# A change to a kernel

A Trainium2 kernel in raw Bass. Each change is traced through the code before it is run; then its result is given, and at the end why.

## The inputs

From the reference program:

~~~python
D_MODEL = 1024
BATCH = 1
SEQ = 512
DEPTH = 2
DEC_BATCH = 8
DEC_SEQ = 1
PAST_LEN = 1024
PAGE_SIZE = 128
N_PAGES = PAST_LEN // PAGE_SIZE
RG_WIDTH = D_MODEL
RG_BLOCKS = 8
RG_BLOCK_W = RG_WIDTH // RG_BLOCKS
RG_CONV_W = 4
RG_C = 8.0
GLA_HEADS = 4
GLA_DK = D_MODEL // (2 * GLA_HEADS)
GLA_DV = D_MODEL // GLA_HEADS
GLA_RANK = 16
GLA_TAU = 16.0
GLA_CHUNK = 64
NSA_HEADS = 16
NSA_KV_HEADS = 4
NSA_HPG = NSA_HEADS // NSA_KV_HEADS
NSA_DH = D_MODEL // NSA_HEADS
CMP_BLOCK = 32
CMP_STRIDE = 16
CMP_RATIO = CMP_BLOCK // CMP_STRIDE
SEL_BLOCK = 64
TOP_N = 16
WINDOW = 512
NSA_Q_BLOCK = 64
D_FF = ((8 * D_MODEL + 3 * 256 - 1) // (3 * 256)) * 256
KV_W = 2 * NSA_KV_HEADS * NSA_DH
IN_SIZES = (RG_WIDTH, RG_WIDTH,
            GLA_HEADS * GLA_DK, GLA_HEADS * GLA_DK, GLA_HEADS * GLA_DV, GLA_HEADS * GLA_DV, GLA_RANK,
            NSA_HEADS * NSA_DH, KV_W, KV_W, KV_W, 3 * NSA_HEADS,
            3 * D_MODEL)
D_IN = sum(IN_SIZES)
EPS = 1e-6
NEG = -1e30
~~~

The reference program's inputs, by name, type and shape:

~~~text
x_prompt: float32 [1, 512, 1024]
x_sample: float32 [8, 1, 1024]
cache_cmp_kv: float32 [2, 80, 128, 2, 4, 64]
cache_slc_kv: float32 [2, 80, 128, 2, 4, 64]
cache_win_kv: float32 [2, 8, 512, 2, 4, 64]
state_gla: float32 [2, 8, 4, 128, 256]
state_rglru: float32 [2, 8, 1024]
state_conv: float32 [2, 8, 3, 1024]
page_table: int32 [8, 8]
norm_mix_g: float32 [2, 1024]
w_in: float32 [2, 1024, 10816]
rg_conv_w: float32 [2, 4, 1024]
rg_conv_b: float32 [2, 1024]
rg_w_a: float32 [2, 8, 128, 128]
rg_b_a: float32 [2, 1024]
rg_w_x: float32 [2, 8, 128, 128]
rg_b_x: float32 [2, 1024]
rg_lambda: float32 [2, 1024]
gla_w_a: float32 [2, 16, 512]
gla_b_a: float32 [2, 512]
gla_norm_g: float32 [2, 256]
nsa_q_norm_g: float32 [2, 64]
nsa_k_norm_g: float32 [2, 3, 64]
nsa_phi_k: float32 [2, 32, 64, 64]
nsa_phi_v: float32 [2, 32, 64, 64]
nsa_cmp_pe: float32 [2, 2, 32, 64]
w_rg_out: float32 [2, 1024, 1024]
w_gla_out: float32 [2, 1024, 1024]
w_nsa_out: float32 [2, 1024, 1024]
w_out: float32 [2, 1024, 1024]
norm_ffn_g: float32 [2, 1024]
w_ffn_gate: float32 [2, 1024, 2816]
w_ffn_up: float32 [2, 1024, 2816]
w_ffn_down: float32 [2, 2816, 1024]
~~~

## The kernel

This version passes the check below. Parts that the changes do not touch are left out, as marked.

~~~python
import numpy as np
import concourse.bass as bass
from concourse import mybir
F32 = mybir.dt.float32
U8 = mybir.dt.uint8
I32 = mybir.dt.int32
U32 = mybir.dt.uint32
ALU = mybir.AluOpType
ACT = mybir.ActivationFunctionType
AX = mybir.AxisListType
P = 128
DM, T, NB, L = 1024, 512, 8, 2
TA = T + NB
KT = DM // P
NT = T // P
# ... lines 16 to 34 left out
PR = {"mix": 0, "ffn": 8, "cw": 16, "cb": 48, "ba": 56, "bx": 64, "lam": 72, "gba": 80, "gno": 84, "qn": 86, "kn": 87}
# ... lines 36 to 86 left out
        self.eng, self.sem, self.count = eng, sem, count
# ... lines 88 to 91 left out
    def wait(self, n=None):
# ... lines 93 to 96 left out
def slabs_of_layer():
# ... lines 98 to 119 left out
    for br, t in enumerate(("w_rg_out", "w_gla_out", "w_nsa_out")):
        for hf in range(2):
            add(f"mg{hf}{br}", "w_in", 0, KT, IN["merge"] + br * DM + 512 * hf, 512)
            add(f"mo{hf}{br}", t, 0, KT, 512 * hf, 512)
    for hf in range(2):
        add(f"wo{hf}", "w_out", 0, KT, 512 * hf, 512)
    marks.append(len(s))
    for c in range((FT + 3) // 4):
        w = min(512, FF - 512 * c)
        add(f"fg{c}", "w_ffn_gate", 0, KT, 512 * c, w)
        add(f"fu{c}", "w_ffn_up", 0, KT, 512 * c, w)
    for hf in range(2):
        for r in range(0, FT, 8):
            add(f"fd{hf}{r}", "w_ffn_down", r, min(8, FT - r), 512 * hf, 512)
    marks.append(len(s))
    return s, marks
def tiles_of_layer():
# ... lines 137 to 139 left out
    t += [(("gv", i, tt), "act") for i in range(2) for tt in range(NT + 1)]
    t += [(("gr", i), "act") for i in range(KT)]
    t += [(("gate", tt), "act") for tt in range(NT + 1)]
    t += [(("cmp", tt), "act") for tt in range(NT + 1)]
    t += [(("nq", i), "dve") for i in range(KT)]
    t += [((n, tt), "dve") for n in ("slc", "win") for tt in range(NT + 1)]
    for br in range(3):
# ... lines 147 to 153 stand in the diff
    return t
NSLOT = 3
def build(nc, A, O, C):
    sems = {}
    def sem(name):
        if name not in sems:
            sems[name] = nc.alloc_semaphore(name)
        return sems[name]
# ... lines 162 to 165 left out
    xT, hT, oaT, obT, ocT = (sb(n, [P, KT, TA]) for n in ("xT", "hT", "oaT", "obT", "ocT"))
# ... lines 167 to 176 left out
    rstd = sb("rstd", [P, 2, 8])
    ARENA = 15728
    arena = sb("arena", [P, ARENA])
    pair = [nc.alloc_psum_tensor(f"pair{i}", [P, 2, 512], F32) for i in range(4)]
    bank = [pair[i // 2][:, i % 2, :] for i in range(8)]
    gate_rows = nc.dram_tensor("gate_rows", [NB, 3 * NH], F32, kind="Internal").ap()
    cmp_rows = nc.dram_tensor("cmp_rows", [2, P, 2 * NB * NCS], F32, kind="Internal").ap()
    HA = TA // 2
    def both(i):
        return pair[i][:, :, 0:HA]
    def two(ap):
        return ap.rearrange("p (a b) -> p a b", a=2)
# ... lines 189 to 192 left out
    class Space:
        def __init__(self, flat):
            self.flat, self.at, self.end = flat, 0, flat.shape[1]
        def take(self, *dims):
            n = int(np.prod(dims))
            assert self.at + n <= self.end, (self.at, n, self.end)
            v = self.flat[:, self.at:self.at + n]
            self.at += n
            if len(dims) == 2:
                v = v.rearrange("p (a b) -> p a b", a=dims[0])
            if len(dims) == 3:
                v = v.rearrange("p (a b c) -> p a b c", a=dims[0], b=dims[1])
            if len(dims) == 4:
                v = v.rearrange("p (a b c d) -> p a b c d", a=dims[0], b=dims[1], c=dims[2])
            return v
    def flat(t):
        return t[:, :, :].rearrange("p a b -> p (a b)")
# ... lines 210 to 214 left out
    def pieces(name):
        return 4 if name.startswith("mo") and name.endswith("2") else 2 * KT if name.startswith("nq") else 1
    def slab_view(name):
        _, _, rt, _, w = SLABS[name]
        i = names.index(name)
        return ring[:, i % NSLOT, 0:rt * w].rearrange("p (k n) -> p k n", k=rt)
    def slab_ready(name):
        i = names.index(name)
        return sem(f"slab_in{i % NSLOT}"), 16 * sum(pieces(n) for n in names[i % NSLOT:i + 1:NSLOT])
    def slab_used(name):
        n, d = name.rstrip("0123456789"), name[len(name.rstrip("0123456789")):]
        if n in ("mg", "mo"):
            key = (n, int(d[0]), int(d[1]), 1)
        elif n == "gv":
            key = (n, int(d), NT)
        elif n in ("gate", "slc", "win", "cmp"):
# ... lines 231 to 236 stand in the diff
            key = (n, min(2 * int(d) + 1, FT // 2 - 1))
        else:
            key = (n, min(4 * int(d or 0) + 3, FT - 1))
        return sem("proj_done"), TI[key] + 1
    def load_slab(eng, name, l):
        t, r0, rt, c0, w = SLABS[name]
        i = names.index(name)
# ... lines 244 to 266 left out
    def proj_pair(key):
        return key[1] % 4 if key[0] == "fd" else TI[key] % 2
    def wait_proj_bank(pe, key):
        i = TI[key] - 2
        if key[0] == "fd":
            i = TI[("fd", 0)] - 1 if key[1] < 4 else TI[key] - 4
        if i < 0:
            return
        for e in ("act", "dve"):
            if key[0] == "fd" or TILES[i][1] == e:
                pe.wait_ge(sem(f"proj_read_{e}"), sum(1 for _, x in TILES[:i + 1] if x == e))
    def wait_proj(eng, key):
        eng.wait_ge(sem("proj_done"), TI[key] + 1)
    def proj_T(pe, key, lhs, rhs, nk=KT, m=P, made=None):
        wait_proj_bank(pe, key)
        o = proj_pair(key)
        for half in range(2):
            for k in range(nk):
                if made and half == 0:
                    pe.wait_ge(sem(made), k + 1)
                last = pe.matmul(pair[o][0:m, half, 0:HA], lhs(k), rhs[:, k, half * HA:(half + 1) * HA],
                                 start=(k == 0), stop=(k == nk - 1))
        last.then_inc(sem("proj_done"), 1)
    def proj_rows(pe, key, tt, slab, w):
        wait_proj_bank(pe, key)
        big = pair[proj_pair(key)][:, 0, :]
# ... lines 293 to 299 left out
                last = pe.matmul(big[0:rows, 0:w], hT[:, k, tt * P:tt * P + rows], slab[:, k, 0:w],
                                 start=(k == 0), stop=(k == KT - 1))
        last.then_inc(sem("proj_done"), 1)
    def quarters(key, tt, dst):
        big = pair[proj_pair(key)][:, 0, :]
        if tt < NT:
# ... lines 306 to 326 stand in the diff
    def nth_product(q, prod):
        return 7 * q + ORDER.index(prod)
    def step_bank(q, prod):
# ... lines 330 to 339 stand in the diff
        m, j, kh = int(name[1]) - 1, int(name[2]) - 1, half_tiles(q)
        col = 2 * P * (STEPS[q][-1] % 2) + m * P
        return slab_view(step_slab(q))[:, kh * j:kh * j + kh, col:col + P]
    def input_block(x, name):
        j, n, kh = int(name[1]) - 1, int(name[2]) - 1, x.shape[1] // 2
        return x[:, kh * j:kh * j + kh, n * HA:(n + 1) * HA]
    def wait_product(eng, q, prod):
        if prod == "P4":
            wait_proj(eng, STEPS[q])
        else:
            eng.wait_ge(sem("st_product"), 6 * q + ORDER.index(prod) + 1)
    def product(pe, q, prod, wsum, inputs, made=None):
        n, a, b = nth_product(q, prod), LEFT[prod], RIGHT[prod]
        x, xsum = inputs[set_of(q)]
        if n >= 8:
            q0, prod0 = (n - 8) // 7, ORDER[(n - 8) % 7]
            if prod0 == "P1":
                pe.wait_ge(sem("st_kept"), q0 + 1)
            else:
                pe.wait_ge(*sums_done(q0, LAST_READ[prod0]))
        if a[0] == "S":
            pe.wait_ge(sem("st_weights"), 4 * q + MADE_W[a])
            a = wsum(q, a)
# ... lines 363 to 369 stand in the diff
        kh = half_tiles(q)
        for k in range(kh):
            if made:
                pe.wait_ge(*normed(made, "h", k + 1))
            last = pe.matmul(step_bank(q, prod), a[:, k, :], b[:, k, :], start=(k == 0), stop=(k == kh - 1))
        last.then_inc(sem("proj_done" if prod == "P4" else "st_product"), 1)
    def weight_sums(dve, q, wsum):
        s_, v = slab_ready(step_slab(q))
        dve.wait_ge(s_, v)
        if q >= 2:
            wait_product(dve, q - 2, "P7")
        done = sem("st_weights")
        dve.tensor_tensor(wsum(q, "S1"), weight_block(q, "A21"), weight_block(q, "A22"), ALU.add).then_inc(done, 1)
        dve.tensor_tensor(wsum(q, "S3"), weight_block(q, "A11"), weight_block(q, "A21"), ALU.subtract).then_inc(done, 1)
        dve.wait_ge(done, 4 * q + MADE_W["S1"])
# ... lines 385 to 393 stand in the diff
        dve.wait_ge(done, n + MADE_X["T1"])
# ... lines 395 to 400 stand in the diff
    def quarters_of(t):
        return {"11": t[:, 0, 0:HA], "12": t[:, 0, HA:TA], "21": t[:, 1, 0:HA], "22": t[:, 1, HA:TA]}
    def add_product(dve, q, name, dst, a, prod, op=ALU.add, made=None):
        wait_product(dve, q, prod)
        if made:
            dve.wait_ge(*sums_done(q, made))
        dve.tensor_tensor(dst, a, step_bank(q, prod), op).then_inc(sem("st_sums"), 1)
    def stored_sums(dve, q, t):
        c_ = quarters_of(t)
        dve.wait_ge(sem("st_kept"), q + 1)
        add_product(dve, q, "U2", c_["21"], c_["11"], "P6")
        add_product(dve, q, "C11", c_["11"], c_["11"], "P2")
        add_product(dve, q, "U5", c_["22"], c_["21"], "P5", made="U2")
# ... lines 414 to 416 left out
        add_product(dve, q, "C21", c_["21"], c_["21"], "P4", ALU.subtract, made="U3")
        dve.wait_ge(*sums_done(q, "C21"))
    def added_sums(dve, q, t, u1, u2, u5):
        c_, done = quarters_of(t), sem("st_sums")
        dve.wait_ge(sem("st_kept"), q + 1)
        dve.tensor_tensor(c_["11"], c_["11"], u1, ALU.add).then_inc(done, 1)
        add_product(dve, q, "U2", u2, u1, "P6")
        add_product(dve, q, "C11", c_["11"], c_["11"], "P2", made="X11")
        add_product(dve, q, "U5", u5, u2, "P5", made="U2")
        add_product(dve, q, "C12", c_["12"], c_["12"], "P3", made="U5")
        dve.wait_ge(*sums_done(q, "C12"))
        dve.tensor_tensor(c_["12"], c_["12"], u5, ALU.add).then_inc(done, 1)
        add_product(dve, q, "C22", c_["22"], c_["22"], "P7")
        add_product(dve, q, "U3", u2, u2, "P7")
        dve.wait_ge(*sums_done(q, "C22"))
        dve.tensor_tensor(c_["22"], c_["22"], u5, ALU.add).then_inc(done, 1)
        dve.wait_ge(*sums_done(q, "U3"))
        dve.tensor_tensor(c_["21"], c_["21"], u2, ALU.add).then_inc(done, 1)
        add_product(dve, q, "C21", c_["21"], c_["21"], "P4", ALU.subtract, made="X21")
    def keep_first(act, q, dst):
        wait_product(act, q, "P1")
        act.activation(dst, step_bank(q, "P1"), ACT.Copy).then_inc(sem("st_kept"), 1)
    def open_slab(pe, name):
        s, v = slab_ready(name)
        pe.wait_ge(s, v)
        return slab_view(name)
    def bc(ap, n):
        return ap.unsqueeze(len(ap.shape)).to_broadcast(list(ap.shape) + [n])
    def rep(ap, n):
        return ap.unsqueeze(1).to_broadcast([ap.shape[0], n, ap.shape[1]])
    xr = arena[:, 0:5 * DM].rearrange("p (t n) -> p t n", t=5)
    lmask_in = arena[:, 5 * DM:6 * DM].bitcast(I32)
    pg_in = arena[:, 6 * DM:6 * DM + NB // 2 + NB * NPG].bitcast(I32)
    page_rows = NB // 2
    with nc.Block() as block:
        @block.sync
        def _(sp):
# ... lines 454 to 456 left out
            for ct in range(NB // 2):
                for b2 in range(2):
                    src = A["page_table"][2 * ct + b2].unsqueeze(1).to_broadcast([NPG, 8]).unsqueeze(2)
                    sp.dma_start(pg_in[b2 * 64:b2 * 64 + 64, ct:ct + 1], src,
                                 allow_slow_non_contiguous=True).then_inc(sem("pages_in"), 16)
            sp.dma_start(pg_in[:, NB // 2:], A["page_table"].rearrange("(a b) t -> a (b t)", a=1)
                         .to_broadcast([P, NB * NPG])).then_inc(sem("pages_in"), 16)
# ... lines 464 to 475 left out
        @block.vector
        def _(dve):
            for k in range(KT):
                dve.wait_ge(sem("io_turned"), k + 1)
                dve.tensor_copy(xT[:, k, 0:T], bank[k % 4][:, :])
                dve.tensor_copy(xT[:, k, T:TA], bank[4 + k % 4][:, 0:NB]).then_inc(sem("io_copied"), 1)
# ... lines 482 to 487 stand in the diff
    def norm_pe(pe, tag, ms):
        pe.wait_ge(*normed(tag, "sum", KT - 1))
        for tt, n in TOKENS:
            last = pe.matmul(bank[6][0:n, tt:tt + 1], ms[:, tt * P:tt * P + n], ones[:, 0:1], start=True, stop=True)
        last.then_inc(sem("norm_sum"), 1)
# ... lines 493 to 499 stand in the diff
        if k >= 2:
            act.wait_ge(*normed(tag, "sum", max(k - 2, 1)))
        act.activation(tag_sq[tag][k % 2], xT[:, k, :], ACT.Square).then_inc(sem("norm_sq"), 1)
    def add_square(dve, tag, k, ms):
        dve.wait_ge(*normed(tag, "sq", k + 1))
        if k >= 2:
            dve.wait_ge(*normed(tag, "sum", k - 1))
        dve.tensor_tensor(ms, tag_sq[tag][0] if k == 1 else ms, tag_sq[tag][k % 2], ALU.add
                          ).then_inc(sem("norm_sum"), 1)
# ... lines 509 to 511 left out
    def norm_root(act, tag):
        act.wait_ge(*normed(tag, "ms", 1))
        for ap in token_columns(rstd[:, 0, :]):
# ... lines 515 to 518 left out
    def norm_mean(dve, own, tag):
        dve.wait_ge(*normed(tag, "sum", KT))
        m, b = token_columns(rstd[:, 0, :]), token_columns(bank[6])
        own.tick(dve.tensor_scalar(m[0], b[0], 1.0 / DM, EPS, ALU.mult, ALU.add))
        own.wait()
        dve.tensor_scalar(m[1], b[1], 1.0 / DM, EPS, ALU.mult, ALU.add).then_inc(sem("norm_ms"), 1)
    def norm_dve(dve, own, tag, gain):
        dve.wait_ge(*normed(tag, "rt", 2))
        m, r = token_columns(rstd[:, 0, :]), token_columns(rstd[:, 1, :])
# ... lines 528 to 534 stand in the diff
    tag_sq = {}
    OCF, OBF = flat(ocT), flat(obT)
    with nc.Fori(0, L) as l:
        for cnt in own_counts.values():
            cnt[0] = 0
        sp0 = Space(arena[:, :])
        prow = sp0.take(P)
# ... lines 542 to 550 left out
        tag_sq["mix"] = [sp0.take(TA) for _ in range(2)]
# ... lines 552 to 554 left out
        AC, VB = ocT, obT
# ... lines 556 to 562 left out
        with nc.Block() as block:
            @block.sync
            def _(sp):
# ... lines 566 to 569 left out
                rows(PR["mix"], as_rows(A["norm_mix_g"][l]))
                rows(PR["ffn"], as_rows(A["norm_ffn_g"][l]))
# ... lines 572 to 585 left out
                for r in range(2):
                    sp.dma_start(kgain[:, r, :], A["nsa_k_norm_g"][l][r + 1].unsqueeze(0).to_broadcast([P, DH])
# ... lines 588 to 596 left out
            def _(pe):
                norm_pe(pe, "mix", ms0)
# ... lines 599 to 604 left out
                spread_roots_pe(pe, "mix")
                def gates(n):
# ... lines 607 to 612 left out
                    for j in range(2):
                        for half in range(2):
                            last = pe.matmul(pair[2 + j][:, half, 0:HA], gw[:, j, n, :],
                                             XC[n % 2][:, half * HA:(half + 1) * HA], start=True, stop=True)
                    last.then_inc(sem("rg_gate"), 1)
                for nm in ("rgx", "rgy"):
                    for i in range(2):
                        w = open_slab(pe, f"{nm}{i}")
                        for m in range(4):
                            n = 4 * i + m
                            proj_T(pe, (nm, n), lambda k: w[:, k, m * P:(m + 1) * P], hT,
# ... lines 624 to 628 left out
                ga, gk = open_slab(pe, "ga"), open_slab(pe, "gk")
                proj_T(pe, ("ga", 0), lambda k: ga[:, k, :], hT, m=RANK)
# ... lines 631 to 634 left out
                proj_T(pe, ("gk", 0), lambda k: gk[:, k, 0:P], hT)
            @block.scalar
            def _(act):
# ... lines 638 to 640 left out
                for k in range(KT):
                    square_tile(act, "mix", k)
                norm_root(act, "mix")
# ... lines 644 to 647 left out
                def evac_x(n):
# ... lines 649 to 651 left out
                    act.activation(two(XP[n % 2][:, 3:3 + TA]), both(proj_pair(("rgx", n))),
                                   ACT.Copy).then_inc(sem("proj_read_act"), 1)
                def gate_tanh(n):
# ... lines 655 to 658 left out
                    for j, (dst, b) in enumerate(((TR, 4), (TX, 5))):
                        act.activation(two(dst[n % 2]), both(2 + j), ACT.Tanh, scale=0.5,
# ... lines 661 to 671 left out
                def gelu(n):
                    wait_proj(act, ("rgy", n))
                    act.activation(two(oaT[:, n, :]), both(proj_pair(("rgy", n))),
# ... lines 675 to 688 left out
            def _(dve):
                own = Own(dve, sem("dve_own"), own_counts["dve"])
                for k in range(1, KT):
                    add_square(dve, "mix", k, ms0)
                norm_mean(dve, own, "mix")
# ... lines 694 to 698 left out
                norm_dve(dve, own, "mix", "mix")
                dve.wait_ge(sem("sp_ln"), 1)
                own(dve.tensor_scalar(pk[:, 3, :], pk[:, 1, :], 1.0, 1.0, ALU.add, ALU.subtract))
# ... lines 702 to 746 left out
                for n in range(KT):
# ... lines 748 to 755 left out
                    dve.tensor_tensor(oaT[:, n, :], oaT[:, n, :], XC[1], ALU.mult).then_inc(sem("rg_states"), 1)
                    dve.wait_ge(sem("rg_states"), n + 1)
        sp1 = Space(arena[:, :])
# ... lines 759 to 761 left out
        keep1 = sp1.at
# ... lines 763 to 771 left out
        oc1 = Space(OCF)
        NZ = oc1.take(GH * TA)
        oc1.at = 0
# ... lines 775 to 786 left out
        with nc.Block() as block:
# ... lines 788 to 798 left out
            def _(pe):
                w = open_slab(pe, "gk")
                for m in range(1, 4):
                    proj_T(pe, ("gk", m), lambda k: w[:, k, m * P:(m + 1) * P], hT)
                pe.wait_ge(sem("proj_read_act"), 2 * KT + 1)
                pe.wait_ge(sem("kc_in"), 16)
                for h in range(GH):
                    if h >= 2:
                        pe.wait_ge(sem("gl_z"), h - 1)
                    for half in range(2):
                        last = pe.matmul(pair[2 + h % 2][:, half, 0:HA], gwa[0:RANK, h * DK:(h + 1) * DK],
                                         GA[0:RANK, half * HA:(half + 1) * HA], start=True, stop=True)
                    last.then_inc(sem("gl_zp"), 1)
                w = open_slab(pe, "gq")
                for m in range(4):
                    proj_T(pe, ("gq", m), lambda k: w[:, k, m * P:(m + 1) * P], hT)
                for i in range(2):
                    w = open_slab(pe, f"gv{i}")
# ... lines 817 to 820 left out
                def gate_steps(m):
                    key = ("gr", m)
                    if m % 4 == 0:
                        gr[0] = open_slab(pe, f"gr{m // 4}")
# ... lines 825 to 827 left out
                    for half in range(2):
                        for k in range(KT):
                            last = pe.matmul(pair[proj_pair(key)][:, half, 0:HA], gr[0][:, k, m % 4 * P:(m % 4 + 1) * P],
                                             hT[:, k, half * HA:(half + 1) * HA], start=(k == 0), stop=(k == KT - 1))
# ... lines 832 to 834 left out
                def scores(h, i):
# ... lines 836 to 843 left out
                    for c_ in range(NT):
                        cs = slice(c_ * P, (c_ + 1) * P)
                        last = pe.matmul(bank[4 + v % 2][:, cs], kk[:, cs], qq[:, cs], start=True, stop=True)
                    last.then_inc(sem("gl_a"), 1)
                def turn_keys(h):
                    pe.wait_ge(sem("gl_kk"), h + 1)
                    for c_ in range(NT):
                        cs = slice(c_ * P, (c_ + 1) * P)
# ... lines 852 to 861 left out
                def outputs(h):
# ... lines 863 to 865 left out
                    for vh in range(2):
                        for c_ in range(NT):
                            cs = slice(c_ * P, (c_ + 1) * P)
# ... lines 869 to 883 left out
                def spread_roots(h):
                    pe.wait_ge(sem("gl_oms"), 2 * h + 2)
                    for c_ in range(NT):
                        last = pe.matmul(bank[7][:, c_ * P:(c_ + 1) * P],
                                         RS[:, 1, c_:c_ + 1].to_broadcast([P, P]), ident, start=True, stop=True)
# ... lines 889 to 912 left out
            def _(act):
                own = Own(act, sem("act_own"), own_counts["act"])
                def evac(key, dst, fn=ACT.Copy, scale=1.0):
                    wait_proj(act, key)
                    act.activation(two(dst), both(proj_pair(key)), fn, scale=scale).then_inc(sem("proj_read_act"), 1)
                wait_proj(act, ("ga", 0))
                act.activation(two(GA[0:RANK, :]), both(proj_pair(("ga", 0)))[0:RANK], ACT.Copy
# ... lines 920 to 941 left out
                def output_gate(m):
                    evac(("gr", m), obT[:, m, :])
# ... lines 944 to 958 left out
                def root_and_gate(h):
# ... lines 960 to 962 left out
                    o = obT[:, 2 * h:2 * h + 2, :]
# ... lines 964 to 987 left out
            def _(dve):
# ... lines 989 to 991 left out
                for ct in range(NB // 2):
                    own(dve.scalar_tensor_tensor(gather[:, 4 * ct:4 * ct + 4], pg_rows[:, ct:ct + 1].to_broadcast([P, 4]),
# ... lines 994 to 1000 left out
                for h in range(GH):
                    dve.wait_ge(sem("gl_zp"), h + 1)
                    dve.tensor_scalar(two(GB[:, h, :]), both(2 + h % 2), par[:, PR["gba"] + h:PR["gba"] + h + 1],
# ... lines 1004 to 1007 left out
                own(dve.scalar_tensor_tensor(GB, GB, 0.0, nz, ALU.min, ALU.subtract))
# ... lines 1009 to 1020 left out
                def diff(h, i):
                    u, half = h * NLV + i, LEVELS[i]
                    b, d = halves(GB[:, h, 0:T], half), halves(W[u % 2], half)
                    mid = b[:, :, 0, half - 1:half].to_broadcast([P, T // (2 * half), half])
                    own.tick(dve.tensor_tensor(d[:, :, 1, :], b[:, :, 1, :], mid, ALU.subtract))
                    dve.tensor_tensor(d[:, :, 0, :], mid, b[:, :, 0, :], ALU.subtract).then_inc(sem("gl_d"), 1)
# ... lines 1027 to 1045 left out
                def decay_logs(h):
                    b = chunks(GB[:, h, 0:T])
                    dve.tensor_tensor(chunks(KK), b[:, :, P - 1:P].to_broadcast([P, NT, P]), b,
                                      ALU.subtract).then_inc(sem("gl_ek"), 1)
# ... lines 1050 to 1122 left out
        sp2.at = keep1
# ... lines 1124 to 1251 left out
        P1 = [sp3.take(512) for _ in range(2)]
# ... lines 1253 to 1495 left out
        sp4.at = keep3
# ... lines 1497 to 1510 left out
        with nc.Block() as block:
# ... lines 1512 to 1515 left out
            def _(pe):
# ... lines 1517 to 1527 left out
                def sums(q):
# ... lines 1529 to 1555 left out
            def _(act):
                own = Own(act, sem("act_own"), own_counts["act"])
                def square(q):
                    act.wait_ge(sem("proj_read_dve"), sum(1 for k, e in TILES[:TI[chain[q]] + 1] if e == "dve"))
# ... lines 1560 to 1601 left out
            def _(dve):
                own = Own(dve, sem("dve_own"), own_counts["dve"])
                own(dve.tensor_scalar(qg, c("qsl"), par[:, PR["qn"]:PR["qn"] + 1], DH ** -0.5, ALU.mult, ALU.mult))
                def evac(q):
                    wait_proj(dve, chain[q])
                    src = pair[proj_pair(chain[q])]
                    if q >= KT:
# ... lines 1609 to 1615 left out
                        last.then_inc(sem("proj_read_dve"), 1)
                    else:
                        dve.tensor_copy(two(NQ[:, chain[q][1], :]), src[:, :, 0:HA]).then_inc(sem("proj_read_dve"), 1)
# ... lines 1619 to 1655 left out
        sp5.at = keep4
# ... lines 1657 to 1669 left out
        def before(size, g):
# ... lines 1671 to 1688 left out
        with nc.Block() as block:
# ... lines 1690 to 1695 left out
            def _(pe):
                def scores(g):
                    i, gp, br, pp = groups[g]
                    n = (i + 1) * P
                    for u in range(n_units(groups[g])):
                        a = u % 2
                        rows = slice(a * DH, (a + 1) * DH)
                        if g:
                            pe.wait_ge(sem("sa_read"), before(n_units, g - 1) + min(u + 1, n_units(groups[g - 1])))
# ... lines 1705 to 1713 left out
                def turn(g, half):
                    i, gp, br, pp = groups[g]
                    packed = n_turns(groups[g]) == 1
                    for a in range(2):
# ... lines 1718 to 1729 left out
                        pe.wait_ge(sem("sa_p"), before(n_soft, g) + u + 1)
                        at = half * (i + 1) if packed else 0
# ... lines 1732 to 1736 left out
                def values(g):
# ... lines 1738 to 1740 left out
                    for name in ("sa_pt_act", "sa_pt_dve"):
                        pe.wait_ge(sem(name), before(n_turns, g + 1))
# ... lines 1743 to 1772 left out
            def _(act):
                def exps(g, u):
                    s, st = SC[:, g % NSL], stat[:, g % NSL]
                    n = (groups[g][0] + 1) * P
                    act.wait_ge(sem("sa_read"), before(n_units, g) + u + 1)
                    act.activation(s[:, u, 0:n], s[:, u, 0:n], ACT.Exp, bias=st[:, u:u + 1], scale=-1.0,
                                   accum_out=st[:, 4 + u:5 + u]).then_inc(sem("sa_e"), 1)
                def comp_exps(g):
                    s = SC[:, g % NSL, 0, 0:2 * P]
                    act.wait_ge(sem("sa_read"), before(n_units, g + 1))
                    act.activation(s, s, ACT.Exp, scale=-1.0).then_inc(sem("sa_e"), 1)
                def copy(g, half):
# ... lines 1785 to 1787 left out
                    act.wait_ge(sem("sa_t_act"), before(n_turns, g) + half + 1)
# ... lines 1789 to 1811 left out
            def _(dve):
                own = Own(dve, sem("dve_own"), own_counts["dve"])
                nsl, dist, dcmp, mcmp = c("nsl"), c("dist"), c("dcmp"), c("mcmp")
                def slot_free(g):
                    if g >= NSL:
                        for name in ("sa_t_act", "sa_t_dve"):
                            dve.wait_ge(sem(name), before(n_turns, g - NSL + 1))
                def biased(g, u):
# ... lines 1820 to 1822 left out
                    dve.wait_ge(sem("sa_s"), before(n_units, g) + u + 1)
# ... lines 1824 to 1829 left out
                def comp_biased(g):
# ... lines 1831 to 1833 left out
                    dve.wait_ge(sem("sa_s"), before(n_units, g) + 2)
                    d = dcmp[:, i * NCP:(i + 1) * NCP].unsqueeze(1).unsqueeze(1).to_broadcast([P, 2, HPG, NCP])
                    dve.tensor_tensor(s.rearrange("p (a h n) -> p a h n", a=2, h=HPG),
                                      pair[0][:, :, 0:P].rearrange("p a (h n) -> p a h n", h=HPG), d, ALU.add
                                      ).then_inc(sem("sa_read"), 1)
                    dve.wait_ge(sem("sa_read"), before(n_units, g) + 1)
                    own(dve.tensor_tensor(heads8(s), heads8(s), bc(nsl[:, 8 * gp:8 * gp + 8], NCP), ALU.mult))
                    own(dve.reduce_max(st[:, 0:8], heads8(s), AX.X))
                    dve.tensor_tensor(heads8(s), bc(st[:, 0:8], NCP), heads8(s), ALU.subtract).then_inc(sem("sa_read"), 1)
                def comp_scale(g):
# ... lines 1844 to 1846 left out
                    dve.wait_ge(sem("sa_e"), before(n_exps, g) + 1)
# ... lines 1848 to 1856 left out
                def roots(g):
                    st = stat[:, g % NSL]
                    dve.wait_ge(sem("sa_e"), before(n_exps, g) + 4)
                    dve.reciprocal(st[:, 4:8], st[:, 4:8]).then_inc(sem("sa_r"), 1)
                def copy(g, half):
# ... lines 1862 to 1864 left out
                    dve.wait_ge(sem("sa_t_dve"), before(n_turns, g) + half + 1)
# ... lines 1866 to 1899 left out
        sp6 = Space(arena[:, :])
# ... lines 1901 to 1933 left out
        def wait_slot(eng, n):
            if NUR <= n < NKU + NUR:
                eng.wait_ge(sem("ku_turned"), 2 * (n - NUR) + 2)
            elif n >= NKU + NUR:
# ... lines 1938 to 1948 left out
        with nc.Block() as block:
            @block.sync
            def _(sp):
                for n in range(NKU + NVU):
# ... lines 1953 to 1960 left out
                    elif n < NKU:
# ... lines 1962 to 1987 left out
            def _(pe):
                def compressed_scores():
                    pe.wait_ge(sem("kc_in"), 48)
                    for u in range(2):
                        for gp in range(2):
                            for j in range(4):
                                rows = slice(32 * j, 32 * j + 32)
                                pe.matmul(bank[3][rows, 64:64 + NCS], QBD[:, 4 * u + j, gp, :], KC6[:, gp, 4 * u + j, :],
                                          start=(u == 0 and gp == 0), stop=(u == 1 and gp == 1))
                    for u in range(2):
                        for gp in range(2):
                            for j in range(4):
                                rows = slice(32 * j, 32 * j + 32)
# ... lines 2001 to 2069 left out
                for bp in range(NB // 2):
                    u = bp // 2
                    quads = [slice(32 * (2 * bp % 4 + e), 32 * (2 * bp % 4 + e) + 32) for e in range(2)]
# ... lines 2073 to 2114 left out
            def _(dve):
# ... lines 2116 to 2209 left out
                own(dve.tensor_tensor(OALL.rearrange("p (u g d) -> p u g d", u=2, g=G),
                                      pair[0][:, :, 0:256].rearrange("p u (g d) -> p u g d", g=G),
# ... lines 2212 to 2220 left out
        weights_space = Space(arena[:, ARENA - 8 * 4 * P:])
        WSUM = {(i, x): weights_space.take(4, P) for i in range(2) for x in ("S1", "S2", "S3", "S4")}
        def wsum(q, name):
            return WSUM[q % 2, name][:, 0:half_tiles(q), :]
        inputs = {}
        sp7 = Space(arena[:, 0:ARENA - 8 * 4 * P])
        MG = sp7.take(KT, TA)
        inputs["hm"] = input_tiles(hT, sp7)
        gate_space = Space(sp7.flat[:, sp7.at:])
        inputs["oa"] = input_tiles(oaT, sp7)
        inputs["ob"] = input_tiles(obT, Space(flat(oaT)))
# ... lines 2232 to 2241 stand in the diff
        ob5 = Space(flat(obT))
        inputs["f0"] = input_tiles(FA[:, 0:8, :], ob5)
        inputs["f8"] = input_tiles(FA[:, 8:16, :], Space(flat(ocT)))
        inputs["f16"] = input_tiles(FA[:, 16:FT, :], Space(flat(oaT)))
        KEPT = [ob5.take(HA) for _ in range(3)]
        def dve_reads(key):
            return sum(1 for _, e in TILES[:TI[key] + 1] if e == "dve")
        def act_reads(key):
            return sum(1 for _, e in TILES[:TI[key] + 1] if e == "act")
        with nc.Block() as block:
            @block.sync
            def _(sp):
                loads_of_phase(sp, 4, l)
            @block.tensor
            def _(pe):
                for q in range(len(MERGE_STEPS)):
# ... lines 2258 to 2269 stand in the diff
                for q, (n, hf, br, i) in enumerate(MERGE_STEPS):
                    if q >= 2 and (n == "mo" or br):
                        act.wait_ge(sem("proj_read_dve"), dve_reads(MERGE_STEPS[q - 1 - (n == "mo")]))
                    gate = MGATE if br else MG[:, 4 * hf + 2 * i:4 * hf + 2 * i + 2, :]
                    keep_first(act, q, gate[:, 0, 0:HA] if n == "mg" else TMP[:, 0, 0:HA])
# ... lines 2275 to 2283 stand in the diff
                input_sums(dve, "hm", inputs)
# ... lines 2285 to 2292 stand in the diff
                    merged = MG[:, 4 * hf + 2 * i:4 * hf + 2 * i + 2, :]
                    gate = MGATE if br else merged
                    stored_sums(dve, q, gate if n == "mg" else TMP)
                    if n == "mo":
                        dve.wait_ge(sem("proj_read_act"), act_reads(("mg", hf, br, i)))
                        if br == 0:
                            dve.tensor_tensor(merged, merged, TMP, ALU.mult).then_inc(sem("proj_read_dve"), 1)
                        else:
# ... lines 2301 to 2313 stand in the diff
                loads_of_phase(sp, 5, l)
# ... lines 2315 to 2324 stand in the diff
                        if n == "fd":
                            pe.wait_ge(sem("proj_read_dve"), dve_reads(("fu", min(k[1] // 2 + 4, FT // 2) - 1)))
                        product(pe, q, "P1", wsum, inputs)
                    for prod in ORDER[1:]:
                        product(pe, q, prod, wsum, inputs)
# ... lines 2330 to 2336 stand in the diff
                            act.wait_ge(sem("proj_read_dve"), dve_reads(("fu", k[0] - 1)))
                        keep_first(act, q, GATE[:, 0, 0:HA])
                        act.wait_ge(*sums_done(q, "C21"))
                        act.activation(GATE, GATE, ACT.Silu).then_inc(sem("proj_read_act"), 1)
                    elif n == "fu":
                        keep_first(act, q, FA[:, 2 * k[0], 0:HA])
                    else:
                        act.wait_ge(*sums_done(q - 1, "U2" if q > NTH["fd", 0, 0, 0] else "C21"))
                        keep_first(act, q, KEPT[0])
            @block.vector
# ... lines 2347 to 2357 stand in the diff
                    if n == "fg":
                        stored_sums(dve, q, GATE)
                    elif n == "fu":
                        i, up = k[0], FA[:, 2 * k[0]:2 * k[0] + 2, :]
                        stored_sums(dve, q, up)
                        dve.wait_ge(sem("proj_read_act"), act_reads(("fg", i)))
                        dve.tensor_tensor(up, up, GATE, ALU.mult).then_inc(sem("proj_read_dve"), 1)
                        if i in (3, 7, FT // 2 - 1):
                            dve.wait_ge(sem("proj_read_dve"), dve_reads(("fu", i)))
                            input_sums(dve, {3: "f0", 7: "f8"}.get(i, "f16"), inputs)
                    else:
                        j = 4 * k[0] + 2 * k[2]
                        added_sums(dve, q, xT[:, j:j + 2, :], *KEPT)
# ... lines 2371 to 2379 left out
    yr = arena[:, 0:5 * DM].rearrange("p (t n) -> p t n", t=5)
    y_turned, y_copied, y_out = sem("io_turned"), sem("io_copied"), sem("io_moved")
    with nc.Block() as block:
        @block.tensor
        def _(pe):
            for tt in range(NT + 1):
# ... lines 2386 to 2388 left out
                for k in range(KT):
                    last = pe.transpose(bank[2 * (tt % 4) + k // 4][0:n, (k % 4) * P:(k % 4 + 1) * P],
                                        xT[:, k, tt * P:tt * P + n], ident)
                last.then_inc(y_turned, 1)
        @block.vector
        def _(dve):
            for tt in range(NT + 1):
                n = P if tt < NT else NB
                dve.wait_ge(y_turned, tt + 1)
                dve.tensor_copy(yr[0:n, tt, :].rearrange("p (a b) -> p a b", a=2), pair[tt % 4][0:n, :, :]
# ... lines 2399 to 2416 left out
def kernel(**inputs):
# ... lines 2418 to 2424 left out
    for name, a in [(n, inputs[n]) for n in _INS] + [("con", con), ("lmask", lmask)]:
# ... lines 2426 to 2430 left out
        outs[name] = nc.dram_tensor(f"out_{name}_dram", shape, _mybir.dt.from_np(_np.dtype("float32")),
                                    kind="ExternalOutput").ap()
# ... lines 2433 to 2435 left out
~~~

## The check

Each version is built for the chip and then run in the instruction-level simulator with its race detector on. The run must end, and the outputs must be finite and agree with the reference within bounds. A version can fail by a data race, a semaphore race, a deadlock, NaN or inf, wrong values, a read of memory that it has not written, or a refusal by the build. The simulator fills memory that was never written with NaN and refuses most reads of bytes that still belong to an earlier tile.

## Change 1, to the kernel above

~~~diff
--- before.py
+++ after.py
@@ -147,7 +147,7 @@
         for hf in range(2):
             for i in range(2):
                 t += [(("mg", hf, br, i), "act"), (("mo", hf, br, i), "dve")]
-    t += [(("wo", i), "dve") for i in range(KT)]
+    t += [(("wo", hf, i), "sums") for hf in range(2) for i in range(2)]
     for i in range(FT // 2):
         t += [(("fg", i), "act"), (("fu", i), "dve")]
     t += [(("fd", hf, r, i), "dve") for hf in range(2) for r in range(0, FT, 8) for i in range(2)]
@@ -231,6 +231,8 @@
             key = (n, NT)
         elif n == "ga":
             key = (n, 0)
+        elif n == "wo":
+            key = (n, int(d), 1)
         elif n == "fd":
             key = (n, int(d[0]), int(d[1:]), 1)
         elif n in ("fg", "fu"):
@@ -306,21 +308,24 @@
             return [(dst, big)]
         return [(dst[:, j * P:(j + 1) * P], big[32 * j:32 * j + NB, 0:P]) for j in range(4)]
     MERGE_STEPS = [(n, hf, br, i) for br in range(3) for hf in range(2) for i in range(2) for n in ("mg", "mo")]
+    WO_STEPS = [("wo", hf, i) for hf in range(2) for i in range(2)]
     FFN_STEPS = [(n, i) for i in range(FT // 2) for n in ("fg", "fu")]
     DOWN_STEPS = [("fd", hf, r, i) for hf in range(2) for r in range(0, FT, 8) for i in range(2)]
-    STEPS = MERGE_STEPS + FFN_STEPS + DOWN_STEPS
+    STEPS = MERGE_STEPS + WO_STEPS + FFN_STEPS + DOWN_STEPS
+    N_WO, N_FFN = len(MERGE_STEPS), len(MERGE_STEPS) + len(WO_STEPS)
     NTH = {key: q for q, key in enumerate(STEPS)}
-    SETS = ["hm", "oa", "ob", "oc", "hf", "f0", "f8", "f16"]
+    SETS = ["hm", "oa", "ob", "oc", "wo", "hf", "f0", "f8", "f16"]
     ORDER = ("P1", "P2", "P5", "P6", "P3", "P7", "P4")
     LEFT = {"P1": "A11", "P2": "A12", "P3": "S4", "P4": "A22", "P5": "S1", "P6": "S2", "P7": "S3"}
     RIGHT = {"P1": "B11", "P2": "B21", "P3": "B22", "P4": "T4", "P5": "T1", "P6": "T2", "P7": "T3"}
     MADE_W = {"S1": 1, "S3": 2, "S2": 3, "S4": 4}
     MADE_X = {"T3": 1, "T1": 2, "T2": 3, "T4": 4}
+    MADE_MERGED = {"T1": 1, "T3": 5, "T2": 6, "T4": 7}
     STORED = ("U2", "C11", "U5", "C12", "C22", "U3", "C21")
     ADDED = ("X11", "U2", "C11", "U5", "C12", "X12", "C22", "U3", "X22", "X21", "C21")
     LAST_READ = {"P2": "C11", "P5": "U5", "P6": "U2", "P3": "C12", "P7": "U3", "P4": "C21"}
     def sums_of(q):
-        return ADDED if STEPS[q][0] == "fd" else STORED
+        return ADDED if STEPS[q][0] in ("fd", "wo") else STORED
     SUMS_BEFORE = [sum(len(sums_of(x)) for x in range(q)) for q in range(len(STEPS))]
     def sums_done(q, name):
         return sem("st_sums"), SUMS_BEFORE[q] + sums_of(q).index(name) + 1
@@ -330,10 +335,12 @@
         return bank[nth_product(q, prod) % 8][:, 0:HA]
     def step_slab(q):
         n, *k = STEPS[q]
+        if n == "wo":
+            return f"wo{k[0]}"
         return f"{n}{k[0] // 2}" if n in ("fg", "fu") else f"{n}{k[0]}{k[1]}"
     def set_of(q):
         n, *k = STEPS[q]
-        return {"mg": "hm", "fg": "hf", "fu": "hf"}.get(n) or (("oa", "ob", "oc")[k[1]] if n == "mo" else f"f{k[1]}")
+        return {"mg": "hm", "fg": "hf", "fu": "hf", "wo": "wo"}.get(n) or (("oa", "ob", "oc")[k[1]] if n == "mo" else f"f{k[1]}")
     def half_tiles(q):
         return min(8, FT - STEPS[q][2]) // 2 if STEPS[q][0] == "fd" else 4
     def weight_block(q, name):
@@ -363,7 +370,7 @@
         else:
             a = weight_block(q, a)
         if b[0] == "T":
-            pe.wait_ge(sem("st_inputs"), 4 * SETS.index(set_of(q)) + MADE_X[b])
+            pe.wait_ge(*input_made(set_of(q), b))
             b = xsum[b]
         else:
             b = input_block(x, b)
@@ -385,9 +392,13 @@
         dve.tensor_tensor(wsum(q, "S2"), wsum(q, "S1"), weight_block(q, "A11"), ALU.subtract).then_inc(done, 1)
         dve.wait_ge(done, 4 * q + MADE_W["S2"])
         dve.tensor_tensor(wsum(q, "S4"), weight_block(q, "A12"), wsum(q, "S2"), ALU.subtract).then_inc(done, 1)
+    def input_made(name, t):
+        at = SETS.index(name)
+        before = 4 * at + (MADE_MERGED["T4"] - 4 if at > SETS.index("wo") else 0)
+        return sem("st_inputs"), before + (MADE_MERGED if name == "wo" else MADE_X)[t]
     def input_sums(dve, name, inputs):
         x, xsum = inputs[name]
-        n, done = 4 * SETS.index(name), sem("st_inputs")
+        n, done = input_made(name, "T3")[1] - 1, sem("st_inputs")
         dve.tensor_tensor(xsum["T3"], input_block(x, "B22"), input_block(x, "B12"), ALU.subtract).then_inc(done, 1)
         dve.wait_ge(done, n + MADE_X["T3"])
         dve.tensor_tensor(xsum["T1"], input_block(x, "B12"), input_block(x, "B11"), ALU.subtract).then_inc(done, 1)
@@ -395,6 +406,22 @@
         dve.tensor_tensor(xsum["T2"], input_block(x, "B22"), xsum["T1"], ALU.subtract).then_inc(done, 1)
         dve.wait_ge(done, n + MADE_X["T2"])
         dve.tensor_tensor(xsum["T4"], xsum["T2"], input_block(x, "B21"), ALU.subtract).then_inc(done, 1)
+    def merged_first(dve, inputs):
+        x, xsum = inputs["wo"]
+        dve.tensor_tensor(xsum["T1"], input_block(x, "B12"), input_block(x, "B11"), ALU.subtract
+                          ).then_inc(sem("st_inputs"), 1)
+    def merged_second(dve, i, inputs):
+        x, xsum = inputs["wo"]
+        done, n = input_made("wo", "T1")
+        ks = slice(2 * i, 2 * i + 2)
+        dve.wait_ge(done, n)
+        dve.tensor_tensor(xsum["T3"][:, ks, :], input_block(x, "B22")[:, ks, :], input_block(x, "B12")[:, ks, :],
+                          ALU.subtract).then_inc(done, 1)
+        dve.tensor_tensor(xsum["T2"][:, ks, :], input_block(x, "B22")[:, ks, :], xsum["T1"][:, ks, :],
+                          ALU.subtract).then_inc(done, 1)
+        dve.wait_ge(done, n + 3 * i + 2)
+        dve.tensor_tensor(xsum["T4"][:, ks, :], xsum["T2"][:, ks, :], input_block(x, "B21")[:, ks, :],
+                          ALU.subtract).then_inc(done, 1)
     def input_tiles(x, space):
         kh = x.shape[1] // 2
         return x, {"T1": input_block(x, "B12"), **{t: space.take(kh, HA) for t in ("T3", "T2", "T4")}}
@@ -482,6 +509,7 @@
             dve.tensor_copy(lmask[:, :], lmask_in)
             dve.wait_ge(sem("pages_in"), 16 * (NB + 1))
             dve.tensor_copy(pg_rows[:, :], pg_in)
+    ROOT_PAIR = {"mix": 2, "ffn": 0}
     PER_NORM = {"sum": KT + 1, "sq": KT, "ms": 2, "rt": 2, "h": KT}
     def normed(tag, what, n):
         return sem(f"norm_{what}"), n + (PER_NORM[what] if tag == "ffn" else 0)
@@ -493,7 +521,7 @@
     def spread_roots_pe(pe, tag):
         pe.wait_ge(*normed(tag, "ms", 2))
         for tt, n in TOKENS:
-            last = pe.matmul(bank[4 + tt // NT][:, tt % NT * P:tt % NT * P + n], rstd[0:n, 1, tt:tt + 1].to_broadcast([n, P]),
+            last = pe.matmul(bank[ROOT_PAIR[tag] * 2 + tt // NT][:, tt % NT * P:tt % NT * P + n], rstd[0:n, 1, tt:tt + 1].to_broadcast([n, P]),
                              ident[0:n, 0:n], start=True, stop=True)
         last.then_inc(sem("norm_sum"), 1)
     def square_tile(act, tag, k):
@@ -528,7 +556,7 @@
         own(dve.reciprocal(r[0], m[0]))
         dve.reciprocal(r[1], m[1]).then_inc(sem("norm_ms"), 1)
         dve.wait_ge(*normed(tag, "sum", KT + 1))
-        both_banks = pair[2].rearrange("p a n -> p (a n)")[:, 0:TA]
+        both_banks = pair[ROOT_PAIR[tag]].rearrange("p a n -> p (a n)")[:, 0:TA]
         for k in range(KT):
             dve.scalar_tensor_tensor(hT[:, k, :], xT[:, k, :], par[:, PR[gain] + k:PR[gain] + k + 1], both_banks,
                                      ALU.mult, ALU.mult).then_inc(sem("norm_h"), 1)
@@ -2232,10 +2260,14 @@
         inputs["oc"] = input_tiles(ocT, Space(flat(obT)))
         MGATE = gate_space.take(2, TA)
         TMP = sp7.take(2, TA)
+        oa4, ob4 = Space(flat(oaT)), Space(flat(obT)[:, 3 * 4 * HA:])
+        inputs["wo"] = MG, {t: oa4.take(4, HA) for t in ("T1", "T3", "T2", "T4")}
+        MKEPT = [ob4.take(HA) for _ in range(3)]
+        hm4 = Space(arena[:, KT * TA:])
+        tag_sq["ffn"] = [hm4.take(TA) for _ in range(2)]
+        ms8 = hm4.take(TA)
         sp8 = Space(arena[:, :])
         FA = sp8.take(FT, TA)
-        tag_sq["ffn"] = [sp8.take(TA) for _ in range(2)]
-        ms8 = sp8.take(TA)
         oa5 = Space(flat(oaT))
         inputs["hf"] = input_tiles(hT, oa5)
         GATE = oa5.take(2, TA)
@@ -2258,12 +2290,13 @@
                     open_slab(pe, step_slab(q))
                     for prod in ORDER:
                         product(pe, q, prod, wsum, inputs)
-                pe.wait_ge(sem("proj_read_dve"), dve_reads(MERGE_STEPS[-1]))
-                for hf in range(2):
-                    w = open_slab(pe, f"wo{hf}")
-                    for m in range(4):
-                        j = 4 * hf + m
-                        proj_T(pe, ("wo", j), lambda k: w[:, k, m * P:(m + 1) * P], MG)
+                pe.wait_ge(sem("proj_read_dve"), dve_reads(("mo", 0, 2, 1)))
+                for q in range(N_WO, N_FFN):
+                    open_slab(pe, step_slab(q))
+                    product(pe, q, "P1", wsum, inputs)
+                    pe.wait_ge(sem("proj_read_dve"), dve_reads(MERGE_STEPS[-1]))
+                    for prod in ORDER[1:]:
+                        product(pe, q, prod, wsum, inputs)
                 norm_pe(pe, "ffn", ms8)
             @block.scalar
             def _(act):
@@ -2275,9 +2308,16 @@
                     if n == "mg":
                         act.wait_ge(*sums_done(q, "C21"))
                         act.activation(gate, gate, ACT.Sigmoid).then_inc(sem("proj_read_act"), 1)
-                for k in range(KT):
-                    act.wait_ge(sem("proj_read_dve"), dve_reads(("wo", k)))
-                    square_tile(act, "ffn", k)
+                for q in range(N_WO, N_FFN):
+                    act.wait_ge(*sums_done(q - 1, "U2" if q > N_WO else "C21"))
+                    keep_first(act, q, MKEPT[0])
+                    if q > N_WO:
+                        act.wait_ge(*sums_done(q - 1, "C21"))
+                        for k in range(2):
+                            square_tile(act, "ffn", 2 * (q - 1 - N_WO) + k)
+                act.wait_ge(*sums_done(N_FFN - 1, "C21"))
+                for k in range(2):
+                    square_tile(act, "ffn", KT - 2 + k)
             @block.vector
             def _(dve):
                 weight_sums(dve, 0, wsum)
@@ -2285,8 +2325,14 @@
                 weight_sums(dve, 1, wsum)
                 input_sums(dve, "oa", inputs)
                 for q, (n, hf, br, i) in enumerate(MERGE_STEPS):
-                    if 1 <= q < len(MERGE_STEPS) - 1:
+                    if q >= 1:
                         weight_sums(dve, q + 1, wsum)
+                    if q == N_WO - 2:
+                        dve.wait_ge(sem("proj_read_dve"), dve_reads(("mo", 0, 2, 1)))
+                        merged_first(dve, inputs)
+                    if q == N_WO - 1:
+                        dve.wait_ge(sem("proj_read_dve"), dve_reads(("mo", 1, 2, 0)))
+                        merged_second(dve, 0, inputs)
                     if q in (8, 16):
                         wait_product(dve, q - 1, "P4")
                         input_sums(dve, ("ob", "oc")[q // 8 - 1], inputs)
@@ -2301,13 +2347,20 @@
                             dve.tensor_tensor(TMP, TMP, MGATE, ALU.mult).then_inc(sem("merged"), 1)
                             dve.wait_ge(sem("merged"), 4 * (br - 1) + 2 * hf + i + 1)
                             dve.tensor_tensor(merged, merged, TMP, ALU.add).then_inc(sem("proj_read_dve"), 1)
-                for j in range(KT):
-                    wait_proj(dve, ("wo", j))
-                    dve.tensor_tensor(two(xT[:, j, :]), both(proj_pair(("wo", j))), two(xT[:, j, :]), ALU.add
-                                      ).then_inc(sem("proj_read_dve"), 1)
-                    if j >= 2:
-                        add_square(dve, "ffn", j - 1, ms8)
-                add_square(dve, "ffn", KT - 1, ms8)
+                dve.wait_ge(sem("proj_read_dve"), dve_reads(MERGE_STEPS[-1]))
+                merged_second(dve, 1, inputs)
+                for q in range(N_WO, N_FFN):
+                    if q + 1 < N_FFN:
+                        weight_sums(dve, q + 1, wsum)
+                    j = 2 * (q - N_WO)
+                    added_sums(dve, q, xT[:, j:j + 2, :], *MKEPT)
+                    if j == 2:
+                        add_square(dve, "ffn", 1, ms8)
+                    if j > 2:
+                        for k in range(j - 2, j):
+                            add_square(dve, "ffn", k, ms8)
+                for k in range(KT - 2, KT):
+                    add_square(dve, "ffn", k, ms8)
         with nc.Block() as block:
             @block.sync
             def _(sp):
@@ -2315,10 +2368,10 @@
             @block.tensor
             def _(pe):
                 spread_roots_pe(pe, "ffn")
-                for q in range(len(MERGE_STEPS), len(STEPS)):
+                for q in range(N_FFN, len(STEPS)):
                     n, *k = STEPS[q]
                     open_slab(pe, step_slab(q))
-                    if q == len(MERGE_STEPS):
+                    if q == N_FFN:
                         product(pe, q, "P1", wsum, inputs, made="ffn")
                         pe.wait_ge(*normed("ffn", "h", KT))
                     else:
@@ -2330,7 +2383,7 @@
             @block.scalar
             def _(act):
                 norm_root(act, "ffn")
-                for q in range(len(MERGE_STEPS), len(STEPS)):
+                for q in range(N_FFN, len(STEPS)):
                     n, *k = STEPS[q]
                     if n == "fg":
                         if k[0]:
@@ -2347,11 +2400,11 @@
             def _(dve):
                 own = Own(dve, sem("dve_own"), own_counts["dve"])
                 norm_mean(dve, own, "ffn")
-                weight_sums(dve, len(MERGE_STEPS), wsum)
+                weight_sums(dve, N_FFN, wsum)
                 norm_dve(dve, own, "ffn", "ffn")
                 dve.wait_ge(*normed("ffn", "h", KT))
                 input_sums(dve, "hf", inputs)
-                for q in range(len(MERGE_STEPS), len(STEPS)):
+                for q in range(N_FFN, len(STEPS)):
                     n, *k = STEPS[q]
                     if q + 1 < len(STEPS):
                         weight_sums(dve, q + 1, wsum)
~~~

### Trace

1. Hunks in order. `tiles_of_layer`: eight `wo` tiles on "dve" become four on "sums". `slab_used` gets a `wo` key. `WO_STEPS`, `N_WO`=24 and `N_FFN`=28 enter `STEPS`; `SETS` gets "wo"; `MADE_MERGED` appears; `sums_of` covers wo. `step_slab` and `set_of` handle wo. `product` waits through `input_made`, and `merged_first`/`merged_second` are new. `ROOT_PAIR` moves the ffn root spread to pair 0. The T tiles of wo lie in oaT, `MKEPT` in obT, and `tag_sq["ffn"]`/`ms8` at arena word 4160. The PE, ACT and DVE bodies of the wo part are rewritten, and the FFN bounds become `N_FFN`.

2. Counts on `proj_done`. P4 of each step increments it once, and `wait_proj(eng, STEPS[q])` waits for `TI[key] + 1`. TILES now holds (wo,0,0),(wo,0,1),(wo,1,0),(wo,1,1) in the order of `WO_STEPS`, after the mo tiles and before fg. The counts agree. `dve_reads` counts "dve" entries only, and the new wo code never increments `proj_read_dve`; the old increments vanish together with their tiles, so `dve_reads(("fu", i))` is exact.

3. Slabs. In `names` the order is mg02, mo02, mg12, mo12, wo0, wo1, fg0, fu0, fg1. With three slots wo0 replaces mo02 (done at q=19), wo1 replaces mg12 (q=22), fu0 replaces wo0 and fg1 replaces wo1. `slab_used("wo0")` gives key ("wo",0,1), which is q=25, the last user; wo1 gives ("wo",1,1), q=27. The DVE reads of a slab precede P3, which needs S4, and P4 follows P3. Can `weight_sums(24)`, issued by DVE in iteration 23 before `stored_sums(23)`, wait for ever? It needs slab wo0 (free after q=19) and P7 of q=22. P7 of q=22 is n=159 and needs n=151 = 7*21+4, P3 of q=21, consumed earlier. No cycle. The body of `load_slab` is left out; the wait keys are all that shows.

4. Weights. `weight_block` for q=24: i=0, columns 0..255; q=25: 256..511 of wo0, with k tiles 0..3 and 4..7. `st_weights` is 4*q+4 with q continuous: iterations 1..23 make 2..24, the wo loop makes 25, 26, 27, and phase 5 makes 28 by `weight_sums(dve, N_FFN, wsum)`. None is missing or made twice.

5. Input counts. hm, oa, ob, oc give 16. `merged_first` gives 17 (T1). `merged_second(0)` waits 17, gives 18 (T3), 19 (T2), waits n+2=19, gives 20 (T4). `merged_second(1)` gives 21, 22, waits n+5=22, gives 23. `MADE_MERGED` says T1 17, T3 21, T2 22, T4 23. For hf, at=5: before = 20+3 = 23, and `input_sums` starts from n=23. All match.

6. Are the merged tiles final when read? T1 reads MG tiles 0..3, finished by (mo,0,2,1) at q=19; the read is at q=22 after `dve_reads(("mo", 0, 2, 1))`. `merged_second(0)` reads tiles 4,5 as B22 and B21, finished by q=21, waited for at q=23. `merged_second(1)` reads tiles 6,7 after the wait for `MERGE_STEPS[-1]`. T1 has its own tile, so B12 stays intact when T3 reads it later. The algebra T3=B22-B12, T2=B22-T1, T4=T2-B21 equals that of `input_sums`. PE reads only B11 in the early P1, under the (mo,0,2,1) wait, then waits for the last merge step before P2.

7. Space in oaT and obT. HA=260. Four tiles of 4*HA fill 16*HA, exactly KT*TA=4160 words of oaT. Who still reads oaT? The ob tiles T3/T2/T4 are read by PE up to q=15; DVE at q=22 has waited for all products of q=21. MKEPT sits at 12*HA..15*HA of obT, above the oc tiles at 0..12*HA, which the mo steps of br=2 read. obT as input ended at q=15. Disjoint.

8. Arena. MG is 0..4160, hm tiles 4160..7280, oa tiles 7280..10400, TMP 10400..11440, weights from 11632. The new `tag_sq` takes 4160..5200 and `ms8` 5200..5720. The hm tiles are last read by PE at q=22. The first square follows `sums_done(24, "C21")`, itself behind every product of q=22. The weights now live during the norm are not touched. FA covers these words only in the next Block, after `norm_pe` has read `ms8`.

9. MKEPT[0] reuse. ACT at q=25 waits `sums_done(24, "U2")`; u1 is read by X11 and U2, both counted by then. At q=24 it waits for C21 of q=23. `st_kept` reaches q+1 per step. DVE's X11 waits for it, and `added_sums` gives 11 increments, matching `ADDED`. xT tiles j=0,2,4,6 with hf, i in order are the right rows.

10. Squares interlock. ACT: squares 0,1 after C21 of 24; 2,3 after C21 of 25 with sum>=1; 4,5 with sum>=2,3; 6,7 with sum>=4,5. DVE: add 1 after q=25, adds 2,3 after q=26, adds 4,5 after q=27, then 6,7. Keep 26 is issued by ACT before the squares that need adds, and square 2 waits for add 1, which follows `added_sums(25)`, whose keep is already issued. The same holds for square 4 (add 2, after q=26, keep 26 issued). No circle. Seven adds give KT-1, as `norm_pe` expects.

11. Banks. q=27 uses products 189..195: banks 5,6,7,0,1,2,3. `norm_pe` writes bank 6 after add 7, which lies behind C21 of q=27 and so behind C11's read of bank 6. The PSUM page says two engines on one bank and quadrant collide, which makes the root spread the place to test. It writes banks 0 and 1. FFN P1 is n=196, bank 4, and runs while DVE reads pair 0: no shared bank. ACT's keep also reads bank 4 only. The later products (5,6,7,0,1,2) follow `normed("ffn", "h", KT)`. Had pair 2 stayed, bank 4 would clash; `ROOT_PAIR` closes this. `both_banks` uses the same pair.

12. Ring waits across the seam. n=168 (q=24 P1, bank 0) waits for n=160, P4 of q=22, `sums_done(22, "C21")`, which DVE reaches without needing q=24. n=197 waits for n=189, P1 of q=27, `st_kept` 28. `LAST_READ` names U3 for P7 and C12 for P3, both the last reads in `added_sums`.

13. Same-engine hazards on DVE: T4 waits for T2, T3 and T2 wait for T1, add_square waits for its predecessor, and C11, U5, X12 and C21 carry their waits. Operands are fp32 in SBUF with at most one PSUM input, so they are legal. Rounding of one more seven-product matmul in fp32 is of the kind already used for mo and fd, though its growth against the bounds cannot be computed here.

14. Weighing. No fault was found in counts, space, banks or order. The riskiest new access is the ffn root read from pair 0 beside the first FFN product, closed by n=196 falling in bank 4 and by the wait on h before the other products. Remaining doubt lies in left-out loader lines and in the value bounds. The forecast is a pass.

Verdict before the run: it passes the check (chance of passing: 86 in 100).

### Result

The version passed the check. It also gave the right result on a Trainium2 chip.

## Why change 1 passed

A near version failed with a data race:

~~~text
RaceCondition: Single-core race (core 0)
READ(hT) without proper synchronization with prior op WRITE(hT) which is DVE instruction #1595, but this READ is only synchronized with DVE instructions through #1594.
Prior Instruction I-14761 : DVE TensorTensor wait:S[st_inputs]>=23 out=[dt.float32@hT_set+260:[[4160, 128], [520, 4], [1, 260]]] in=[dt.float32@hT_set+260:[[4160, 128], [520, 4], [1, 260]], dt.float32@hT_set:[[4160, 128], [520, 4], [1, 260]]] op=AluOpType.subtract  update:S[st_inputs]++1
[cut]
~~~

From that version to this one:

~~~diff
--- before.py
+++ after.py
@@ -395,5 +395,5 @@
     def input_made(name, t):
         at = SETS.index(name)
-        before = 4 * at + (len(MADE_MERGED) + 2 - 4 if at > SETS.index("wo") else 0)
+        before = 4 * at + (MADE_MERGED["T4"] - 4 if at > SETS.index("wo") else 0)
         return sem("st_inputs"), before + (MADE_MERGED if name == "wo" else MADE_X)[t]
     def input_sums(dve, name, inputs):
~~~

The easiest place to break is the base count on `st_inputs` for the sets after "wo". hm, oa, ob and oc add 4 each, 16 in all. "wo" adds 7: one in `merged_first`, three in each of two `merged_second` calls. So hf must start from 23. The passing line gives `4 * at + (MADE_MERGED["T4"] - 4 ...)` = 20 + 3 = 23. T3 then makes 24 and T1 makes 25, the value that readers of T1 wait for.

The near line gave 20 + (4 + 2 - 4) = 22, since `MADE_MERGED` has four entries but its last value is 7. The T1 write then waits for 22 + 1 = 23, already met by "wo". This is the message's DVE TensorTensor with `wait:S[st_inputs]>=23` and output `hT_set+260`, which is `input_block(x, "B12")`, the place of T1. Readers of T1 waited for 24, which T3 alone reaches. That is why the read is ordered only through DVE #1594, one short of #1595.

The message cuts off the reader: likely the T2 subtraction on the same engine or the P5 matmul. The rule comes from the code and the message: a wait on a semaphore that one engine raises in order, as DVE does `st_inputs`, must name at least the count that its producer's own increment reaches. For the Vector engine, the Trainium skill's page on DVE perf modes adds that its DRAIN does not make a same-engine read-after-write safe.

The trace in hindsight. The forecast was right. Step 5 decided it: it recounted 16, then 17 to 23 for "wo", and got before = 23 for hf, the number the near version had as 22. Step 3 left the body of `load_slab` open and step 13 left the value bounds open; the pass in the simulator and the right result on the chip settle both for this version.

To carry over. When one group in a shared semaphore sequence starts to make more increments than the others, recount the base of every later group from the increments actually issued, not from the number of names in a table.
